# A change to a kernel

A Trainium2 kernel in raw Bass. Each change is traced through the code before it is run; then its result is given, and at the end why.

## The inputs

From the reference program:

~~~python
D_MODEL = 2048
BATCH = 1
SEQ = 256
DEPTH = 2
S5_WIDTH = D_MODEL // 2
S5_GROUP = 16
S5_GROUPS = S5_WIDTH // S5_GROUP
S5_STATE = 64
DA_HEADS = 8
DA_HEAD_DIM = 64
DA_V_DIM = 2 * DA_HEAD_DIM
DA_WIDTH = DA_HEADS * DA_V_DIM
E_IN = 2 * S5_WIDTH + 4 * DA_WIDTH
E_OUT = S5_WIDTH + DA_WIDTH
FOX_HEADS = 16
FOX_HEAD_DIM = D_MODEL // FOX_HEADS
FOX_WIDTH = FOX_HEADS * FOX_HEAD_DIM
O_IN = 4 * FOX_WIDTH + FOX_HEADS
Q_BLOCK = 128
N_EVEN = (DEPTH + 1) // 2
N_ODD = DEPTH // 2
EPS = 1e-6
kernel_name = "hybrid_s5_diffattn_fox_block"
~~~

The reference program's inputs, by name, type and shape:

~~~text
x: float32 [1, 256, 2048]
e_norm: float32 [1, 2048]
e_w_in: float32 [1, 2048, 6144]
e_w_out: float32 [1, 2048, 2048]
s5_lambda_re: float32 [1, 64, 64]
s5_lambda_im: float32 [1, 64, 64]
s5_log_dt: float32 [1, 64]
s5_b_re: float32 [1, 64, 64, 16]
s5_b_im: float32 [1, 64, 64, 16]
s5_c_re: float32 [1, 64, 16, 64]
s5_c_im: float32 [1, 64, 16, 64]
s5_d: float32 [1, 1024]
s5_w_glu: float32 [1, 1024, 1024]
s5_b_glu: float32 [1, 1024]
da_q_norm: float32 [1, 128]
da_k_norm: float32 [1, 128]
da_lambda_q1: float32 [1, 64]
da_lambda_k1: float32 [1, 64]
da_lambda_q2: float32 [1, 64]
da_lambda_k2: float32 [1, 64]
da_out_norm: float32 [1, 128]
o_norm: float32 [1, 2048]
o_w_in: float32 [1, 2048, 8208]
o_b_f: float32 [1, 16]
o_w_out: float32 [1, 2048, 2048]
fox_q_norm: float32 [1, 128]
fox_k_norm: float32 [1, 128]
~~~

## The kernel

This version passes the check below. Parts that the changes do not touch are left out, as marked.

~~~python
from contextlib import ExitStack
import math
import numpy as np
import concourse.bass as bass
from concourse import mybir
F32 = mybir.dt.float32
F32R = mybir.dt.float32r
I32 = mybir.dt.int32
ALU = mybir.AluOpType
ACT = mybir.ActivationFunctionType
AX = mybir.AxisListType
P = 128
T = 256
NT = T // P
D = 2048
KT = D // P
CW = 512
UK = 2
UNITS = KT // UK
RING = 4
# ... lines 21 to 25 left out
NCH = T // HOP
TB = 8
TH = TB // 2
DA_PAIRS = 4
FOX_GROUPS = 4
# ... lines 31 to 46 left out
CH_FOX = CH_OUT0 + D // CW
CH_OUT1 = CH_FOX + 4 * FOX_GROUPS
CH_END = CH_OUT1 + D // CW
# ... lines 50 to 100 left out
def build(nc, d, out_dram):
    ctx = ExitStack()
    with ctx:
# ... lines 104 to 107 left out
        raw = sb("raw", [P, RING, UK * CW])
        wh = sb("wh", [P, RING, UK * CW], F32R)
        wl = sb("wl", [P, RING, UK * CW], F32R)
# ... lines 111 to 116 left out
        res = sb("res", [P, NT, D])
# ... lines 118 to 133 left out
        ident = carve("con", P)
# ... lines 135 to 177 left out
        qk = carve("scr", NT, CW)
        vz = carve("scr", NT, CW)
# ... lines 180 to 195 left out
        x1_st = [carve("scr", NT, CW) for _ in range(2)]
        used["scr"] = main0 + FOX_GROUPS * FOX_HEADS * 3 * P
        sq = carve("scr", 2, CW)
# ... lines 199 to 232 left out
        keep = res.rearrange("p t n -> p (t n)")
# ... lines 234 to 238 left out
        bank = [ctx.enter_context(nc.psum_tensor(f"bank{i}", [P, CW], F32)) for i in range(8)]
        acc = [bank[0:2], bank[2:4]]
        trb, scb, xb, yb = bank[4], bank[5], bank[6], bank[7]
        out0_acc = [[xb, yb], acc[1], acc[0], acc[1]]
        raw_in = [sem(f"raw_in{i}") for i in range(RING)]
        raw_half, hi_half, lo_half, first_half = (sem(n) for n in ("raw_half", "hi_half", "lo_half", "first_half"))
        hi_done = sem("hi_done")
        lo_done = sem("lo_done")
        unit_used = sem("unit_used")
# ... lines 248 to 251 left out
        out_done = sem("out_done")
# ... lines 253 to 278 left out
        x1_done, x1_kept, x1_ps, x1_hi, x1_lo, x1_ssq, r2_done, r2_sum = (sem(n) for n in
            ("x1_done", "x1_kept", "x1_ps", "x1_hi", "x1_lo", "x1_ssq", "r2_done", "r2_sum"))
# ... lines 281 to 297 left out
        def unit_rows(w, kt0, n=UK):
# ... lines 299 to 301 left out
        def _(sp):
            def load(c, j, src):
                dst = raw[:, j % RING, :]
                if isinstance(c, int) and (c, j) == (0, 0):
                    sp.dma_start(dst[:, 0:CW], src[:, 0, :]).then_inc(raw_half, 16)
                    sp.dma_start(dst[:, CW:2 * CW], src[:, 1, :]).then_inc(raw_in[0], 32)
                elif len(src.shape) == 3:
                    sp.dma_start(dst.rearrange("p (k n) -> p k n", k=src.shape[1]), src).then_inc(raw_in[j % RING], 32)
                else:
                    dst = dst.rearrange("p (k b n) -> p k b n", k=UK, b=2)
                    for k in range(UK):
                        sp.dma_start(dst[:, k, :, :], src[:, k, :, :]).then_inc(raw_in[j % RING], 16)
            def chunk(c, cols, rot_kt=0):
                for j in range(UNITS):
                    src = cols(j)
                    if isinstance(c, int):
                        if UNITS * c + j >= RING:
                            sp.wait_ge(lo_done, UNITS * c + j - RING + 1)
                    load(c, j, src)
            w_e, w_eo, w_o, w_oo, w_g = d["e_w_in"][0], d["e_w_out"][0], d["o_w_in"][0], d["o_w_out"][0], d["s5_w_glu"][0]
            def s5_cols(j):
                if c == 0:
                    q = slice(j * UK * P, (j + 1) * UK * P)
                    sp.dma_start(res[:, :, q], d["x"][0].rearrange("(t p) n -> p t n", p=P)[:, :, q]).then_inc(x_in[j], 16)
                return unit_rows(w_e, UK * j)[:, :, CW * c:CW * (c + 1)]
            for c in range(2):
                chunk(CH_S5 + c, s5_cols)
            def pair_cols(w, base, width, j, at):
                v = unit_rows(w, UK * j)[:, :, base:base + 2 * width]
                return v.rearrange("p k (b s) -> p k b s", b=2)[:, :, :, bass.ds(at, 2 * HD)]
            def steps_of(w, base, width, ch, trips):
                for i in range(trips):
                    for c in (0, 1):
                        chunk(ch + 2 * i + c, lambda j: pair_cols(w, base + 2 * width * c, width, j, 2 * HD * i))
            steps_of(w_e, 2 * S5W, S5W, CH_DA, DA_PAIRS)
            for c in (2, 3):
                chunk(CH_Z + c - 2, s5_cols)
            chunk(CH_GLU, lambda j: w_g.rearrange("(k p) n -> p k n", p=P)[:, j:j + 1, :])
            sp.wait_ge(y_ps, DA_PAIRS)
            sp.dma_start(res[:, :, :], d["x"][0].rearrange("(t p) n -> p t n", p=P)).then_inc(res_in, 16)
            for c in range(4):
                chunk(CH_OUT0 + c, lambda j: unit_rows(w_eo, OUT0_KT[j])[:, :, CW * c:CW * (c + 1)])
            for c in range(4):
                chunk(CH_FOX + c, lambda j: unit_rows(w_o, UK * j)[:, :, D * c:D * c + CW])
            with sp.Fori(1, FOX_GROUPS) as i:
                for c in range(4):
                    at = sp.snap(i * CW + D * c)
                    for j in range(UNITS):
                        need = sp.snap(i * FOX_UNITS + (UNITS * (CH_FOX + c) + j - RING + 1))
                        sp.wait_ge(lo_done, need)
                        load(None, j, unit_rows(w_o, UK * j)[:, :, bass.ds(at, CW)])
            for c in range(4):
                chunk(CH_OUT1 + c, lambda j: unit_rows(w_oo, UK * j)[:, :, CW * c:CW * (c + 1)])
            sp.wait_ge(x1_done, 16)
            sp.dma_start(out_dram[0, P:2 * P, 3 * CW:4 * CW], res[:, 1, 3 * CW:4 * CW]).then_inc(out_done, 16)
            sp.wait_ge(out_done, 16 * 5)
        @block.tensor
        def _(pe):
            def unit_ready(c, j):
                pe.wait_ge(lo_done, (c * UNITS) + (j + 1))
            def rows_unit(c, j, left, kts, pair, out=None):
                lh, ll = left
                unit_ready(c, j)
                end = isinstance(c, int) and (c, j) == (CH_END - 1, UNITS - 1)
                order = [(a, t) for a in range(UK) for t in range(NT)]
                if end:
                    order = [(a, t) for t in range(NT) for a in range(UK)]
                for a, t in order:
                    kt = kts[a]
                    w_hi, w_lo = wh[:, j % RING, a * CW:(a + 1) * CW], wl[:, j % RING, a * CW:(a + 1) * CW]
                    first, last = j == 0 and a == 0, j == UNITS - 1 and a == UK - 1
                    o = (out or acc[pair])[t][:, :]
                    l_hi, l_lo = lh[:, kt, t * P:(t + 1) * P], ll[:, kt, t * P:(t + 1) * P]
                    nc.tensor.matmul(o, l_hi, w_hi, start=first, stop=False)
                    nc.tensor.matmul(o, l_hi, w_lo, start=False, stop=False)
                    mm = nc.tensor.matmul(o, l_lo, w_hi, start=False, stop=last)
                    if end and (a, t) == (UK - 1, 0):
                        mm.then_inc(first_half, 1)
                mm.then_inc(unit_used, 1)
            def cols_unit(c, j, right, kt_of, banks, nk, width, late=False):
                rh, rl = right
                if (c, j) != (0, 0):
                    unit_ready(c, j)
                for a in range(nk):
                    kt = kt_of(a)
                    if (c, j) == (0, 0):
                        if a == 0:
                            pe.wait_ge(lo_half, 1)
                        else:
                            unit_ready(c, j)
                    first, last = j == 0 and a == 0, j == UNITS - 1 and a == nk - 1
                    for n in range(width // P):
                        if late and j == 0 and n == 4:
                            chunk_start(1, FREE_FOX)
                        o = banks[n // 2][:, (n % 2) * T:(n % 2 + 1) * T]
                        at = a * width + n * P
                        w_hi, w_lo = wh[:, j % RING, at:at + P], wl[:, j % RING, at:at + P]
                        nc.tensor.matmul(o, w_hi, rh[:, kt, :], start=first and n % 2 == 0, stop=False, skip_group_check=True)
                        nc.tensor.matmul(o, w_hi, rl[:, kt, :], start=False, stop=False, skip_group_check=True)
                        mm = nc.tensor.matmul(o, w_lo, rh[:, kt, :], start=False, stop=last, skip_group_check=True)
                        if late and last and n == 3:
                            mm.then_inc(glu_half, 1)
                mm.then_inc(unit_used, 1)
            def chunk_start(pair, free):
                pe.wait_ge(acc_free[pair], free + 1)
            def qk_turn(a, h):
                if h == 0:
                    pe.wait_ge(qk_ready, 2 * a + 2)
                n = head_no(a, h)
                if a:
                    if h:
                        pe.wait_ge(x_read, 2 * a)
                    else:
                        pe.wait_ge(yt_lo, n)
                else:
                    pe.wait_ge(bc_c, 4)
                o = (trb, yb)[h]
                for b in range(2):
                    for t in range(NT):
                        at = b * T + h * HD
                        mm = nc.tensor.transpose(o[:, b * T + t * P:b * T + (t + 1) * P],
                                                 qk[:, t, at:at + HD], ident)
                mm.then_inc(qkt_ps, 1)
            def scores(a, h, comp):
# ... lines 426 to 433 left out
                for o, t, w in ((0, 1, T), (T, 0, P)):
                    mm = nc.tensor.matmul(scb[:, o:o + w], s_sb[:, 2 * h + comp, t * P:(t + 1) * P],
                                          qkt[:, h, 1, 0:w], start=True, stop=True)
                mm.then_inc(sc_ps, 1)
            def p_turn(a, h):
# ... lines 439 to 444 left out
                for b in range(3):
                    mm = nc.tensor.transpose(trb[:, b * P:(b + 1) * P],
                                             s_sb[:, 2 * h, b * P:(b + 1) * P], ident)
                mm.then_inc(pt_ps, 1)
# ... lines 449 to 461 left out
            def y_turn(a, h):
# ... lines 463 to 467 left out
                for t in range(NT):
                    mm = nc.tensor.transpose(o[:, t * P:(t + 1) * P], y_o[:, h, t, :], ident)
                mm.then_inc(yt_ps, 1)
# ... lines 471 to 484 left out
            def fox_qk_turn(i, h):
# ... lines 486 to 491 left out
                for b, x in enumerate((q_f, k_f)):
                    for t in range(NT):
                        mm = nc.tensor.transpose(trb[:, b * T + t * P:b * T + (t + 1) * P],
                                                 x[:, t, h * HD:(h + 1) * HD], ident)
                mm.then_inc(qkt_ps, 1)
            def fox_scores(i, h):
                pe.wait_ge(qkt_sb, fox_no(i, h) + 1)
                pe.wait_ge(sc_max, fox_score(i, h))
                for o, t, w in ((0, 1, T), (T, 0, P)):
                    mm = nc.tensor.matmul(scb[:, o:o + w], qkt[:, h % 2, 0, t * P:(t + 1) * P],
                                          qkt[:, h % 2, 1, 0:w], start=True, stop=True)
                mm.then_inc(sc_ps, 1)
            def fox_p_turn(i, h):
# ... lines 505 to 509 left out
                for b in range(3):
                    mm = nc.tensor.transpose(trb[:, b * P:(b + 1) * P], s_sb[:, h, b * P:(b + 1) * P], ident)
                mm.then_inc(pt_ps, 1)
            def fox_values(i, h):
# ... lines 514 to 519 left out
                nc.tensor.matmul(yb[:, 0:P], w[:, 2 * P:3 * P], v[0], start=True, stop=True)
                nc.tensor.matmul(yb[:, P:2 * P], w[:, 0:P], v[0], start=True, stop=False)
                nc.tensor.matmul(yb[:, P:2 * P], w[:, P:2 * P], v[1], start=False, stop=True).then_inc(pv_ps, 1)
            def fox_y_turn(i, h):
                pe.wait_ge(y_ready, fox_no(i, h) + 2)
                pe.wait_ge(yt_lo, fox_no(i, h) + 1)
                for t in range(NT):
                    mm = nc.tensor.transpose(xb[:, t * P:(t + 1) * P], y_o[:, h % 2, t, :], ident)
                mm.then_inc(yt_ps, 1)
# ... lines 529 to 542 left out
            def s5_turn(i, k):
# ... lines 544 to 554 left out
                o = (xb, yb)[k % 2]
                for e in range(2):
                    for r in range(2):
                        at = (2 * e + r) * P
                        mm = nc.tensor.transpose(o[:, at:at + P], ba[:, r, 2 * k + e, :], ident)
                mm.then_inc(t_ps, 1)
            def s5_near(i, h):
# ... lines 562 to 565 left out
                o = (xb, yb)[h]
                for e in range(TH):
# ... lines 568 to 571 left out
                    mm = nc.tensor.matmul(o[0:32, at:at + 16], ident[:, 32 * e:32 * e + 32],
                                          diag_d[:, h, :], start=False, stop=True)
                mm.then_inc(near_ps, 1)
            def s5_in_x(i, h):
# ... lines 576 to 579 left out
                o = (xb, yb)[h]
                for e in range(TH):
                    t = TH * h + e
                    for r in range(2):
                        at = r * (TH * NCH) + e * NCH
                        mm = nc.tensor.matmul(o[:, at:at + NCH], xin[:, t, r, :], u4[:, TB * i + t, :], start=True, stop=True)
                mm.then_inc(x_ps, 1)
            def s5_out_near(i):
                pe.wait_ge(x_read, 2 * i + 1)
                pe.wait_ge(near_sb, 2 * i + 2)
                for t in range(TB):
                    nc.tensor.matmul(xb[:, t * NCH:(t + 1) * NCH], near[:, t, :], u4[:, TB * i + t, :],
                                     start=t == 0, stop=False, skip_group_check=True)
            def s5_out_y(i, h):
                pe.wait_ge(h_done, 2 * i + (h + 1))
                if h == 0:
                    pe.wait_ge(ca_done, i + 1)
                for e in range(TH):
                    t = TH * h + e
                    for r in range(2):
                        mm = nc.tensor.matmul(xb[:, t * NCH + 1:(t + 1) * NCH], ca[:, r, t, 32:32 + P],
                                              hst[h][:, r, e * NCH:(e + 1) * NCH - 1], start=False, stop=r == 1,
                                              skip_group_check=True)
                if h:
                    mm.then_inc(y_ps, 1)
            def s5_first_turns(n, s):
                for i in range(DA_PAIRS):
                    for k in range(2):
                        if T_SLOT[k] == s5_at(n, s, i):
                            s5_turn(i, k)
            def beside(n, s, heads):
                s5_first_turns(n, s)
                turns = any(T_SLOT[2] == s5_at(n, s, i) for i in range(DA_PAIRS))
                if not turns:
                    s5(n, s)
                for a, at in heads:
                    attention(a, at)
                if turns:
                    s5(n, s)
            def s5(n, s):
                for i in range(DA_PAIRS):
                    at = s5_at(n, s, i)
                    for k in range(2, 4):
                        if T_SLOT[k] == at:
                            s5_turn(i, k)
                    for h in range(2):
                        if NEAR_SLOT[h] == at:
                            s5_near(i, h)
                    for h in range(2):
                        if X_SLOT[h] == at:
                            s5_in_x(i, h)
                    if YN_SLOT == at:
                        s5_out_near(i)
                    for h in range(2):
                        if Y_SLOT[h] == at:
                            s5_out_y(i, h)
            pe.wait_ge(pool_const, 1)
            pe.wait_ge(rows_in, 16)
            nc.tensor.transpose(xb[:, 0:16], rows_e, ident[0:16, 0:16]).then_inc(prm_ps, 1)
            def tiles(b):
                pe.wait_ge(x_in[b], 16)
                if b >= 2:
                    pe.wait_ge(tile_lo, 2 * (b - 1))
                for e in range(2):
                    for t in range(NT):
                        kt = 2 * b + e
                        mm = nc.tensor.transpose(bank[4 + b % 2][:, e * T + t * P:e * T + (t + 1) * P],
                                                 res[:, t, kt * P:(kt + 1) * P], ident)
                mm.then_inc(tile_ps, 1)
            def parameters():
                pe.wait_ge(par_in, 16 * 12)
                pe.wait_ge(prm_ld, 1)
                nc.tensor.transpose(xb[:, 64:96], lamr_r, ident[0:GP, 0:GP])
                nc.tensor.transpose(xb[:, 96:128], lami_r, ident[0:GP, 0:GP])
                nc.tensor.transpose(xb[:, 160:197], rows, ident[0:37, 0:37])
                pe.wait_ge(prm_rows, 1)
                nc.tensor.transpose(xb[:, 128:160], ldt_r.rearrange("p a b -> p (a b)"), ident[0:GP, 0:GP])\
                    .then_inc(prm_ps, 1)
            def c_turn(k):
                if k == 0:
                    pe.wait_ge(c_twice, 1)
                    pe.wait_ge(prm_ang, 1)
                    pe.wait_ge(rbc_done, 1)
                for e in range(CT // 2):
                    a = CT // 2 * (k % 2) + e
                    mm = nc.tensor.transpose(bank[4 + k][:, e * P:(e + 1) * P],
                                             c_n[:, k // 2, a, :, :].rearrange("p g n -> p (g n)"), ident)
                mm.then_inc(c_ps_in, 1)
            def warm(n):
                for k in range(n):
                    nc.tensor.transpose(yb[:, 0:P], ident, ident)
            for b in range(TLEAD):
                tiles(b)
                if b == 0:
                    warm(6)
            for c in range(2):
                chunk_start(c, 0)
                for j in range(UNITS):
                    if c == 0:
                        pe.wait_ge(tile_lo, UK * (j + 1))
                    cols_unit(CH_S5 + c, j, (xh, xl), lambda a: UK * j + a, acc[c], UK, CW)
                    if c == 0 and j + TLEAD < UNITS:
                        tiles(j + TLEAD)
                    if c == 1 and j == 1:
                        pe.wait_ge(diag_done, 1)
                        nc.tensor.matmul(yb[:, 0:T], ones, rbc, start=True, stop=True).then_inc(rbc_ps, 1)
                    if c == 1 and j == 2:
                        parameters()
            def step(i, first):
                for c in range(2):
                    chunk_start(c, i + FREE_DA)
                    for j in range(UNITS):
                        s = c * UNITS + j
                        rows_unit(2 * i + (CH_DA + c), j, (xh, xl), (UK * j, UK * j + 1), c)
                        beside(i, s, ([] if first else [(i - 1, s)]) + [(i, s - 2 * UNITS)])
                        if first and 3 <= s < UNITS - 1:
                            c_turn(s - 3)
            for i in range(DA_PAIRS):
                step(i, i == 0)
            for c in range(2):
                chunk_start(c, FREE_Z)
                for j in range(UNITS):
                    cols_unit(CH_Z + c, j, (xh, xl), lambda a: UK * j + a, acc[c], UK, CW)
                    beside(DA_PAIRS, c * UNITS + j, [(DA_PAIRS - 1, c * UNITS + j)])
            glu_banks = [acc[0][0], acc[0][1], acc[1][0], acc[1][1]]
            pe.wait_ge(s5_lo, DA_PAIRS)
            chunk_start(0, FREE_FOX)
            for j in range(UNITS):
                cols_unit(CH_GLU, j, (yh, yl), lambda a: j, glu_banks, 1, S5W, late=True)
            def x1_turn(n):
                pe.wait_ge(x1_done, 2 * (n + 1))
                if n == 0:
                    pe.wait_ge(yt_lo, 2 * DA_PAIRS + 1)
                for b in range(2):
                    o = bank[4 + 2 * (n % 2) + b]
                    if n >= 2:
                        pe.wait_ge(x1_lo, 4 * (n - 2) + 2 * b + 2)
                    for e in range(2):
                        for t in range(NT):
                            at = (2 * b + e) * P
                            mm = nc.tensor.transpose(o[:, e * T + t * P:e * T + (t + 1) * P],
                                                     x1_st[n % 2][:, t, at:at + P], ident)
                    mm.then_inc(x1_ps, 1)
            for n in range(4):
                if n:
                    pe.wait_ge(glu_sig, CT)
                if n == 3:
                    pe.wait_ge(x1_done, 4)
                for j in range(UNITS):
                    if n == 0 and j == 0:
                        pe.wait_ge(yt_lo, 2 * DA_PAIRS + 1)
                    if n == 0 and j >= 4:
                        pe.wait_ge(glu_lo, OUT0_KT[j] + UK)
# ... lines 733 to 736 left out
            def fox_gates():
                pe.wait_ge(wf_lo, 1)
                for kt in range(KT):
                    for x, first, last in ((xh, kt == 0, False), (xl, False, kt == KT - 1)):
                        mm = nc.tensor.matmul(yb[0:32, 0:T], wf2[:, kt, :], x[:, kt, :], start=first, stop=last)
                mm.then_inc(f_ps, 1)
            def fox_turn():
                pe.wait_ge(f_sbuf, 1)
                for t in range(NT):
                    mm = nc.tensor.transpose(yb[:, 400 + 32 * t:432 + 32 * t], f_sb[:, t * P:(t + 1) * P], ident[0:32, 0:32])
                mm.then_inc(f_tps, 1)
            def fox_sums():
                pe.wait_ge(f_ls, 1)
                nc.tensor.matmul(yb[:, 64:80], upto, ls[:, 0, :], start=True, stop=True)
                nc.tensor.matmul(yb[:, 80:96], ones, ls[:, 0, :], start=True, stop=False)
                nc.tensor.matmul(yb[:, 80:96], upto, ls[:, 1, :], start=False, stop=True)
                nc.tensor.matmul(yb[0:16, 128:256], ls[:, 0, :], upto, start=True, stop=True)
                nc.tensor.matmul(yb[0:16, 256:384], ls[:, 0, :], ones, start=True, stop=False)
                nc.tensor.matmul(yb[0:16, 256:384], ls[:, 1, :], upto, start=False, stop=True)\
# ... lines 756 to 768 left out
            for c in range(4):
                if c < 2:
                    pe.wait_ge(x1_done, 6 + 2 * c)
                else:
                    chunk_start(c % 2, FREE_FOX + 1)
                for j in range(UNITS):
# ... lines 775 to 777 left out
                    rows_unit(CH_FOX + c, j, (xh, xl), (UK * j, UK * j + 1), c % 2)
                    side(s)
                    fox_early(0, s)
            with pe.Fori(1, FOX_GROUPS) as i:
                for c in range(4):
                    chunk_start(c % 2, 2 * i + (FREE_FOX + c // 2))
                    for j in range(UNITS):
                        s = c * UNITS + j
                        rows_unit(4 * i + (CH_FOX + c), j, (xh, xl), (UK * j, UK * j + 1), c % 2)
                        fox_late(i - 1, s, LATE_PV, LATE_PT, LATE_YT)
                        fox_early(i, s)
            for n in range(4):
                if n < 2:
                    chunk_start(n, FREE_OUT1)
                else:
                    pe.wait_ge(x1_done, 8 + 2 * (n - 1))
                for j in range(UNITS):
# ... lines 795 to 798 left out
                    rows_unit(CH_OUT1 + n, j, (yh, yl), (UK * j, UK * j + 1), n % 2)
                    if n == 0:
                        fox_late(FOX_GROUPS - 1, j, OUT1_PV, OUT1_PT, OUT1_YT)
        def split_hi(act, c, j):
# ... lines 803 to 805 left out
            act.wait_ge(unit_used, c * UNITS + (j - RING + 2)) if not (isinstance(c, int) and c * UNITS + j < RING) else None
# ... lines 807 to 814 left out
        def _(act):
# ... lines 816 to 838 left out
            def squares(t):
                nc.scalar.activation(junk, res[:, t, :], ACT.Square, accum_out=ssq[:, t:t + 1]).then_inc(ssq_done, 1)
# ... lines 841 to 846 left out
            nc.scalar.activation(wh[:, 0, 0:CW], raw[:, 0, 0:CW], ACT.Copy).then_inc(hi_half, 1)
            act.wait_ge(raw_in[0], 32)
            nc.scalar.activation(wh[:, 0, CW:2 * CW], raw[:, 0, CW:2 * CW], ACT.Copy).then_inc(hi_done, 1)
# ... lines 850 to 852 left out
            def chunk_tokens(half, k):
                act.wait_ge(acc_free[half], 2)
                s, q = k // 4, k % 4
                src = uz[32 * q:32 * q + 32, 4 * half:4 * half + 4, :].rearrange("p k (c s) -> p k c s", s=HOP)
                dst = u4[32 * s:32 * s + 32, 16 * half:16 * half + 16, :].rearrange("p (k q) c -> p k q c", q=4)
# ... lines 858 to 860 left out
            def c_out(k):
                act.wait_ge(c_ps_in, k + 1)
                for g in range(2):
                    at = slice(64 * g, 64 * g + 64)
# ... lines 865 to 868 left out
            def table(k):
                half = slice(TB * k, TB * k + TB)
                act.wait_ge(tab_ang, k + 1)
                nc.scalar.activation(cos_t[:, half, :], sin_t[:, half, :], ACT.Abs).then_inc(tab_abs, 1)
                nc.scalar.activation(sin_t[:, half, :], sin_t[:, half, :], ACT.Sin, scale=SIN_SCALE)
                act.wait_ge(tab_abs, k + 1)
                nc.scalar.activation(cos_t[:, half, :], cos_t[:, half, :], ACT.Sin, scale=-SIN_SCALE, bias=half_pi)\
                    .then_inc(tab_done, 1)
            def s5_turned(i, k):
# ... lines 878 to 880 left out
                nc.scalar.activation(xin[:, 2 * k:2 * k + 2, :, :].rearrange("p i r n -> p (i r n)"), (xb, yb)[k % 2][:, :],
                                     ACT.Copy).then_inc(xin_sb, 1)
            def s5_near(i, h):
# ... lines 884 to 887 left out
                src = (xb, yb)[h][0:32, 0:256].rearrange("p (i k c) -> p i k c", i=TH, k=HOP)
# ... lines 889 to 894 left out
            def s5_pad(i, r):
# ... lines 896 to 898 left out
                for g in range(2):
                    at = slice(64 * g, 64 * g + 64)
# ... lines 901 to 976 left out
            def qk_out(i):
                act.wait_ge(unit_used, i * (2 * UNITS) + (UNITS * (CH_DA + 1) + 1))
                if not (isinstance(i, int) and i == 0):
                    act.wait_ge(qkt_ps, i * 2)
                nc.scalar.activation(qk[:, 0, :], acc[0][0][:, :], ACT.Copy, scale=r_tok[:, 0:1])
                nc.scalar.activation(qk[:, 1, :], acc[0][1][:, :], ACT.Copy, scale=r_tok[:, 1:2]).then_inc(acc_free[0], 1)
# ... lines 983 to 991 left out
            def v_out_of(i):
                act.wait_ge(unit_used, i * (2 * UNITS) + (UNITS * (CH_DA + 2) + 1))
                if not (isinstance(i, int) and i == 0):
                    act.wait_ge(y_ready, i * 2 + 1)
                for t in range(NT):
                    ins = nc.scalar.activation(vz[:, t, 0:T], acc[1][t][:, 0:T], ACT.Copy, scale=r_tok[:, t:t + 1])
                ins.then_inc(v_out, 1)
            def z_out(i):
                act.wait_ge(v_out, i + 1)
                for t in range(NT):
                    ins = nc.scalar.activation(vz[:, t, T:2 * T], acc[1][t][:, T:2 * T], ACT.Silu, scale=r_tok[:, t:t + 1])
                ins.then_inc(acc_free[1], 1)
            def qkt_out(a, h):
                act.wait_ge(qkt_ps, head_no(a, h) + 1)
                o = (trb, yb)[h]
# ... lines 1007 to 1066 left out
            def fox_out(i, c):
                x, r = (q_f, k_f, v_f, z_f)[c], r2_tok
                act.wait_ge(unit_used, i * FOX_UNITS + (UNITS * (CH_FOX + c + 1) + 1))
# ... lines 1070 to 1077 left out
                for t in range(NT):
                    ins = nc.scalar.activation(x[:, t, :], acc[c % 2][t][:, :], ACT.Silu if c == 3 else ACT.Copy,
# ... lines 1080 to 1155 left out
            for n in range(CT):
                if n == 0:
                    act.wait_ge(glu_half, 1)
                if n == 4:
                    act.wait_ge(unit_used, UNITS * (CH_GLU + 1) + 1)
                nc.scalar.activation(glu_s[:, n, :], acc[n // 4][n // 2 % 2][:, n % 2 * T:(n % 2 + 1) * T],
# ... lines 1162 to 1169 left out
            def x1_keep(n):
                for t in range(NT):
                    act.wait_ge(x1_done, 2 * n + t + 1)
# ... lines 1173 to 1185 left out
            def side(s):
                if s == 0:
                    x1_up(3)
                if s == 2:
                    act.wait_ge(wf_in, 16)
                    nc.scalar.activation(wf2[:, :, 0:16], wf, ACT.Copy).then_inc(wf_hi, 1)
                if s == 8:
                    act.wait_ge(f_ps, 1)
                    nc.scalar.activation(f_sb, yb[0:32, 0:T], ACT.Copy).then_inc(f_sbuf, 1)
                if s == 10:
                    act.wait_ge(f_z, 1)
                    nc.scalar.activation(lsa, ls, ACT.Abs).then_inc(f_abs, 1)
                    act.wait_ge(f_abs, 1)
                    nc.scalar.activation(lsa, lsa, ACT.Exp, scale=-1.0).then_inc(f_abs, 1)
                if s == 11:
                    act.wait_ge(f_exp1, 1)
                    nc.scalar.activation(lsa, lsa, ACT.Ln).then_inc(f_ln, 1)
                if s == 13:
                    act.wait_ge(c_ps, 1)
                    nc.scalar.activation(c_sb, yb[:, 64:96].rearrange("p (a b) -> p a b", a=2), ACT.Copy).then_inc(c_done, 1)
                    nc.scalar.mul(nct, yb[0:16, 128:384], -1.0).then_inc(c_done, 1)
                if s == 13:
                    act.wait_ge(c_done, 2)
                    act.wait_ge(x1_kept, 4)
                    act.dma_start(decay_rows, nct).then_inc(rows_out, 16)
                if s == 14:
                    act.wait_ge(rows_out, 16)
                if s in (14, 18, 22, 26):
                    n = (s - 14) // 4
                    heads = slice(FOX_HEADS * n, FOX_HEADS * (n + 1))
                    act.dma_start(decay[:, heads, 0:T], decay_rows[heads, :].rearrange("(a h) t -> a h t", a=1)
                                  .to_broadcast([P, FOX_HEADS, T])).then_inc(decay_in[n], 16)
            for s in range(FOX_UNITS):
                split_hi(act, CH_FOX + s // UNITS, s % UNITS + LEAD)
                fox_early(0, s)
                side(s)
            with act.Fori(1, FOX_GROUPS) as i:
                for s in range(FOX_UNITS):
                    split_hi(act, 4 * i + (CH_FOX + s // UNITS), s % UNITS + LEAD)
                    fox_late(i - 1, s, LATE_PT, LATE_YT)
                    fox_early(i, s)
            for n in range(4):
                for j in range(UNITS):
                    if UNITS * (CH_OUT1 + n) + j + LEAD < UNITS * CH_END:
                        split_hi(act, CH_OUT1 + n, j + LEAD)
                    if n == 0:
                        fox_late(FOX_GROUPS - 1, j, OUT1_PT, OUT1_YT)
                if n < 3:
                    act.wait_ge(x1_done, 8 + 2 * (n + 1))
                    act.dma_start(out_dram[0, :, n * CW:(n + 1) * CW].rearrange("(t p) n -> p t n", p=P),
                                  res[:, :, n * CW:(n + 1) * CW]).then_inc(out_done, 16)
            act.wait_ge(x1_done, 15)
            act.dma_start(out_dram[0, 0:P, 3 * CW:4 * CW], res[:, 0, 3 * CW:4 * CW]).then_inc(out_done, 16)
        @block.vector
        def _(dve):
            def link(ins):
                dve_link.inc(ins)
                dve.wait_ge(dve_link.sem, dve_link.value())
            v = nc.vector
            v.memset(half_pi, 0.5 * math.pi)
            v.memset(magic, MAGIC)
            link(v.memset(eps, EPS))
            for k, first in enumerate((yt_lo, y_ready, acc_free[0], acc_free[1], unit_used)):
                v.memset(junk1[:, k:k + 1], 0.0).then_inc(first, 1)
            v.memset(expo, -0.5).then_inc(slopes, 1)
            def tiles_low(b):
                dve.wait_ge(tile_hi, 2 * b + 2)
                for e in range(2):
                    kt = 2 * b + e
                    v.scalar_tensor_tensor(out=xl[:, kt, :], in0=bank[4 + b % 2][:, e * T:(e + 1) * T],
                                           scalar=e_col[:, kt:kt + 1], in1=xh[:, kt, :].bitcast(F32),
                                           op0=ALU.mult, op1=ALU.subtract).then_inc(tile_lo, 1)
            tiles_low(0)
            for half, done, then in ((0, hi_half, lo_half), (1, hi_done, lo_done)):
                at = slice(half * CW, (half + 1) * CW)
                dve.wait_ge(done, 1)
                v.tensor_tensor(wl[:, 0, at], raw[:, 0, at], wh[:, 0, at].bitcast(F32), ALU.subtract).then_inc(then, 1)
            tiles_low(1)
            for j in range(1, LEAD):
                split_lo(dve, 0, j)
            def diagonal():
                dve.wait_ge(r_done, 1)
                dve.wait_ge(pool_const, 1)
                for t in range(NT):
                    ins = v.tensor_scalar(rbc[:, t * P:(t + 1) * P], ident, r_tok[:, t:t + 1], None, ALU.mult)
                ins.then_inc(diag_done, 1)
            def rbc_out():
                dve.wait_ge(rbc_ps, 1)
                v.tensor_copy(rbc, yb[:, 0:T]).then_inc(rbc_done, 1)
            lr, li, ldt, dt, lrdt, th, n, a, b, _, turn, sn, cs, ab, den, t1, t2, kr, ki, nr = prm
            def angles_ready():
                dve.wait_ge(prm_ld, 2)
                v.tensor_copy(lr, xb[:, 64:96])
                v.tensor_copy(li, xb[:, 96:128])
                v.tensor_copy(ldt, xb[:, 128:160]).then_inc(prm_ang, 1)
            def turns():
                dve.wait_ge(prm_ang, 1)
                dve.wait_ge(prm_exp, 1)
                link(v.memset(phc[:, :, GP:GP + 2], 0.0))
                v.tensor_tensor(lrdt, lr, dt, ALU.mult).then_inc(prm_ang, 1)
                link(v.tensor_tensor(th, li, dt, ALU.mult))
                link(v.tensor_scalar(n, th, 1.0 / TWO_PI, MAGIC, ALU.mult, ALU.add))
                link(v.tensor_scalar(n, n, -MAGIC, None, ALU.add))
                link(v.scalar_tensor_tensor(out=a, in0=n, scalar=-PI_A, in1=th, op0=ALU.mult, op1=ALU.add))
# ... lines 1290 to 1346 left out
            def gains():
# ... lines 1348 to 1351 left out
                v.tensor_reduce(ident16, ident.rearrange("p (a h) -> p h a", h=16), AX.X, ALU.add)
                link(v.tensor_reduce(quarter, ident.rearrange("p (a h) -> p a h", h=16), AX.X, ALU.add))
                v.tensor_reduce(of_group, quarter.rearrange("p (q g) -> p g q", g=2), AX.X, ALU.add).then_inc(group_done, 1)
                link(v.memset(g_half, 0.0))
                for c in range(2):
                    rows_of = slice(64 * c, 64 * c + 64)
# ... lines 1358 to 1368 left out
            def angles(k, part):
                batch = slice(TB * k, TB * k + TB)
# ... lines 1371 to 1385 left out
            def s5_far(i, r):
# ... lines 1387 to 1391 left out
                a_ = slice(TB * i, TB * i + TB)
# ... lines 1393 to 1406 left out
            def s5_powers(i, r):
                a_ = slice(TB * i, TB * i + TB)
# ... lines 1409 to 1418 left out
                for g in range(2):
                    at = slice(64 * g, 64 * g + 64)
# ... lines 1421 to 1432 left out
            def tables_of(i, h):
                at = slice(TB * i + TH * h, TB * i + TH * h + TH)
                return [x[:, at, :].rearrange("p (r i) c -> p r (i c)", r=1).to_broadcast([P, 2, TH * NCH])
                        for x in (cos_t, sin_t)]
            def rotate_in(i, h):
# ... lines 1438 to 1445 left out
                x = (xb, yb)[h][:, :].rearrange("p (r n) -> p r n", r=2)
# ... lines 1447 to 1468 left out
            def s5_low(i):
                dve.wait_ge(s5_hi, i + 1)
                at = slice(2 * i, 2 * i + 2)
# ... lines 1472 to 1496 left out
            def cols_out(c, at):
                dve.wait_ge(unit_used, UNITS * (c + 1) + 1)
                for half in range(2):
                    o = acc[c % 2][half][:, :].rearrange("p (a t) -> p a t", a=2)
                    ins = v.tensor_tensor(uz[:, at + 2 * half:at + 2 * half + 2, :], o,
# ... lines 1502 to 1517 left out
            def qk_squares(i, t):
                n = CW // 64
# ... lines 1520 to 1524 left out
            def qk_norm(i, t):
                n = CW // 64
# ... lines 1527 to 1619 left out
            def fox_head_out(i, h):
# ... lines 1621 to 1626 left out
                for t in range(NT):
                    ins = v.scalar_tensor_tensor(out=y_o[:, h % 2, t, :], in0=yb[:, t * P:(t + 1) * P],
# ... lines 1629 to 1676 left out
            for n in range(4):
# ... lines 1678 to 1688 left out
                dve.wait_ge(unit_used, UNITS * (CH_OUT0 + n + 1) + 1)
# ... lines 1690 to 1695 left out
                for t in range(NT):
                    v.tensor_tensor(x1_st[n % 2][:, t, :], res[:, t, n * CW:(n + 1) * CW], out0_acc[n][t][:, :], ALU.add)\
                        .then_inc(x1_done, 1)
            dve.wait_ge(x1_ssq, 8)
            v.tensor_reduce(ssr, ss1, AX.X, ALU.add).then_inc(r2_sum, 1)
            def side(s):
                if s == 0:
                    x1_low(3)
                if s == 2:
                    dve.wait_ge(wf_hi, 1)
                    v.tensor_tensor(wf2[:, :, 16:32], wf, wf2[:, :, 0:16].bitcast(F32), ALU.subtract).then_inc(wf_lo, 1)
                if s == 9:
                    dve.wait_ge(f_tps, 1)
                    dve.wait_ge(r2_done, 1)
                    for part in range(2):
                        for t in range(NT):
                            at = 400 + 32 * t + 16 * part
                            ins = v.scalar_tensor_tensor(out=ls[:, t, :], in0=yb[:, at:at + 16], scalar=r2_tok[:, t:t + 1],
                                                         in1=ls[:, t, :] if part else bf, op0=ALU.mult, op1=ALU.add)
                        if part == 0:
                            link(ins)
                    ins.then_inc(f_z, 1)
                if s == 10:
                    dve.wait_ge(f_abs, 2)
                    v.tensor_scalar(lsa, lsa, 1.0, None, ALU.add).then_inc(f_exp1, 1)
                if s == 12:
                    dve.wait_ge(f_ln, 1)
                    link(v.tensor_scalar(ls, ls, 0.0, None, ALU.min))
                    v.tensor_tensor(ls, ls, lsa, ALU.subtract).then_inc(f_ls, 1)
            for s in range(FOX_UNITS):
                split_lo(dve, CH_FOX + s // UNITS, s % UNITS + LEAD)
                fox_early(0, s)
                side(s)
            dve.wait_ge(decay_done, FOX_GROUPS * FOX_HEADS)
            with dve.Fori(1, FOX_GROUPS) as i:
                dve_link.enter(i - 1, FOX_LINKS)
                for s in range(FOX_UNITS):
                    split_lo(dve, 4 * i + (CH_FOX + s // UNITS), s % UNITS + LEAD)
                    fox_late(i - 1, s, LATE_PV, LATE_YT)
                    fox_early(i, s)
            dve_link.leave(FOX_GROUPS - 1)
            for n in range(4):
                for j in range(UNITS):
                    if UNITS * (CH_OUT1 + n) + j + LEAD < UNITS * CH_END:
                        split_lo(dve, CH_OUT1 + n, j + LEAD)
                    if n == 0:
                        fox_late(FOX_GROUPS - 1, j, OUT1_PV, OUT1_YT)
                if n == 3:
                    dve.wait_ge(first_half, 1)
                else:
                    dve.wait_ge(unit_used, UNITS * (CH_OUT1 + n + 1) + 1)
                if n == 0:
                    dve.wait_ge(x1_kept, 4)
                for t in range(NT):
                    if n == 3 and t == 1:
                        dve.wait_ge(unit_used, UNITS * (CH_OUT1 + n + 1) + 1)
                    at = res[:, t, n * CW:(n + 1) * CW]
                    v.tensor_tensor(at, at, acc[n % 2][t][:, :], ALU.add).then_inc(x1_done, 1)
        @block.gpsimd
        def _(pool):
            g = nc.gpsimd
            def link(ins):
                pool_link.inc(ins)
                pool.wait_ge(pool_link.sem, pool_link.value())
            link(g.memset(ident, 0.0))
            link(g.affine_select(out=ident, in_=ident, compare_op=ALU.not_equal, fill=1.0, base=0,
                                 pattern=[[-1, P]], channel_multiplier=1))
            g.memset(ones, 1.0).then_inc(pool_const, 1)
            link(g.iota(pint.bitcast(I32), pattern=[[0, 1]], base=0, channel_multiplier=1))
            link(g.iota(iot[:, 0:NCH].bitcast(I32), pattern=[[HOP, NCH]], base=0, channel_multiplier=0))
            g.tensor_copy(steps, iot[:, 0:NCH].bitcast(I32)).then_inc(steps_done, 1)
            link(g.memset(later, 1.0))
            link(g.memset(later[:, 0:1], 0.0))
            g.memset(ba, 0.0).then_inc(zeros, 1)
            link(g.iota(iot[:, T:2 * T].bitcast(I32), pattern=[[-1, T]], base=P, channel_multiplier=1))
            link(g.iota(iot[:, 2 * T:2 * T + P].bitcast(I32), pattern=[[-1, P]], base=0, channel_multiplier=1))
            link(g.tensor_copy(dist, iot[:, T:2 * T + P].bitcast(I32)))
            link(g.memset(mask, 0.0))
            link(g.memset(upto, 1.0))
            for o, w, base in ((0, T, P), (T, P, 0)):
                for m, fill in ((dist, FAR), (mask, -FAR)):
                    link(g.affine_select(out=m[:, o:o + w], in_=m[:, o:o + w], compare_op=ALU.is_ge, fill=fill,
                                         base=base, pattern=[[-1, w]], channel_multiplier=1))
            g.affine_select(out=upto, in_=upto, compare_op=ALU.is_ge, fill=0.0,
                            base=0, pattern=[[1, P]], channel_multiplier=-1).then_inc(pool_const, 1)
            pool.wait_ge(ssq_done, 2)
            pool.wait_ge(slopes, 1)
            link(g.tensor_scalar(ssq, ssq, 1.0 / D, EPS, ALU.mult, ALU.add))
            g.tensor_tensor(r_tok, ssq, expo[:, 0:2], ALU.pow).then_inc(r_done, 1)
            def qk_norm(i, t):
                n = CW // 64
                pool.wait_ge(qk_ss, i * NT + (t + 1))
                at = slice(t * n, (t + 1) * n)
                g.tensor_tensor(rnn[:, at], ssn[:, at], expo[:, at], ALU.pow).then_inc(qk_rn, 1)
            def fox_norm(i, b, t):
                m = 4 * (2 * b + t)
                pool.wait_ge(qk_ss, 4 * i + (2 * DA_PAIRS + 2 * b + t + 1))
                link(g.tensor_tensor(rnn[:, m:m + 4], ssn[:, m:m + 4], expo[:, m:m + 4], ALU.pow))
                x = (q_f, k_f)[b][:, t, :].rearrange("p (s e) -> p s e", e=HD)
                rn = rnn[:, m:m + 4].rearrange("p (s e) -> p s e", e=1)
                g.tensor_tensor(x, x, rn.to_broadcast([P, 4, HD]), ALU.mult).then_inc(qk_ready, 1)
            def out_norm(a, h):
                pool.wait_ge(pv_ssq, head_no(a, h) + 1)
                link(g.tensor_tensor(sso[:, 2 * h:2 * h + 2], sso[:, 2 * h:2 * h + 2], eps, ALU.add))
                g.tensor_tensor(rno[:, 2 * h:2 * h + 2], sso[:, 2 * h:2 * h + 2], expo[:, 0:2], ALU.pow).then_inc(pv_rn, 1)
            def step(i):
# ... lines 1802 to 1816 left out
            for n in range(4):
                pool.wait_ge(x1_done, 2 * (n + 1))
                for t in range(NT):
                    ins = g.tensor_copy(res[:, t, n * CW:(n + 1) * CW], x1_st[n % 2][:, t, :])
# ... lines 1821 to 1843 left out
def kernel(**inputs):
# ... lines 1845 to 1854 left out
    out = nc.dram_tensor("out_dram", (1, T, D), F32, kind="ExternalOutput").ap()
    build(nc, args, out)
    r = _run(nc, [arrays], core_ids=[0])
    return r.results[0]["out_dram"]
~~~

## The check

Each version is built for the chip and then run in the instruction-level simulator with its race detector on. The run must end, and the outputs must be finite and agree with the reference within bounds. A version can fail by a data race, a semaphore race, a deadlock, NaN or inf, wrong values, a read of memory that it has not written, or a refusal by the build. The simulator fills memory that was never written with NaN and refuses most reads of bytes that still belong to an earlier tile. The race detector takes semaphore waits and drains, with what follows from them, as order. Queue order serves between TensorE's matmuls and transposes, except in the row-tile case below; on another engine it does not order a compute instruction's write after an earlier compute instruction's read, whatever the distance. It also counts as data races, when nothing orders them, two engines on one PSUM bank and 32-partition quadrant, reads included; two matmuls from different row tiles of one tiling mode into one bank and quadrant; and two Pool instructions in which different Q7 cores both read or both write the same 16 partitions, the cores being counted from each operand's start partition. A wait on an engine's compute instruction covers its earlier compute instructions. Most reads of SBUF or PSUM bytes last written under another tensor's name are refused, padding included.

## Change 1, to the kernel above

~~~diff
--- before.py
+++ after.py
@@ -352,9 +352,9 @@
                         load(None, j, unit_rows(w_o, UK * j)[:, :, bass.ds(at, CW)])
             for c in range(4):
                 chunk(CH_OUT1 + c, lambda j: unit_rows(w_oo, UK * j)[:, :, CW * c:CW * (c + 1)])
-            sp.wait_ge(x1_done, 16)
-            sp.dma_start(out_dram[0, P:2 * P, 3 * CW:4 * CW], res[:, 1, 3 * CW:4 * CW]).then_inc(out_done, 16)
-            sp.wait_ge(out_done, 16 * 5)
+            sp.wait_ge(x1_done, 17)
+            sp.dma_start(out_dram[0, P:2 * P, 3 * CW + T:4 * CW], res[:, 1, 3 * CW + T:4 * CW]).then_inc(out_done, 16)
+            sp.wait_ge(out_done, 16 * 6)
         @block.tensor
         def _(pe):
             def unit_ready(c, j):
@@ -372,6 +372,15 @@
                     first, last = j == 0 and a == 0, j == UNITS - 1 and a == UK - 1
                     o = (out or acc[pair])[t][:, :]
                     l_hi, l_lo = lh[:, kt, t * P:(t + 1) * P], ll[:, kt, t * P:(t + 1) * P]
+                    if end and (a, t) == (UK - 1, 1):
+                        for half in range(2):
+                            n = slice(half * T, (half + 1) * T)
+                            nc.tensor.matmul(o[:, n], l_hi, w_hi[:, n], start=False, stop=False, skip_group_check=True)
+                            nc.tensor.matmul(o[:, n], l_hi, w_lo[:, n], start=False, stop=False, skip_group_check=True)
+                            mm = nc.tensor.matmul(o[:, n], l_lo, w_hi[:, n], start=False, stop=half == 1, skip_group_check=True)
+                            if half == 0:
+                                mm.then_inc(first_half, 1)
+                        continue
                     nc.tensor.matmul(o, l_hi, w_hi, start=first, stop=False)
                     nc.tensor.matmul(o, l_hi, w_lo, start=False, stop=False)
                     mm = nc.tensor.matmul(o, l_lo, w_hi, start=False, stop=last)
@@ -1236,6 +1245,8 @@
                                   res[:, :, n * CW:(n + 1) * CW]).then_inc(out_done, 16)
             act.wait_ge(x1_done, 15)
             act.dma_start(out_dram[0, 0:P, 3 * CW:4 * CW], res[:, 0, 3 * CW:4 * CW]).then_inc(out_done, 16)
+            act.wait_ge(x1_done, 16)
+            act.dma_start(out_dram[0, P:2 * P, 3 * CW:3 * CW + T], res[:, 1, 3 * CW:3 * CW + T]).then_inc(out_done, 16)
         @block.vector
         def _(dve):
             def link(ins):
@@ -1748,7 +1759,14 @@
                     dve.wait_ge(x1_kept, 4)
                 for t in range(NT):
                     if n == 3 and t == 1:
-                        dve.wait_ge(unit_used, UNITS * (CH_OUT1 + n + 1) + 1)
+                        for half in range(2):
+                            if half == 0:
+                                dve.wait_ge(first_half, 2)
+                            else:
+                                dve.wait_ge(unit_used, UNITS * (CH_OUT1 + n + 1) + 1)
+                            at = res[:, 1, n * CW + half * T:n * CW + (half + 1) * T]
+                            v.tensor_tensor(at, at, acc[n % 2][1][:, half * T:(half + 1) * T], ALU.add).then_inc(x1_done, 1)
+                        continue
                     at = res[:, t, n * CW:(n + 1) * CW]
                     v.tensor_tensor(at, at, acc[n % 2][t][:, :], ALU.add).then_inc(x1_done, 1)
         @block.gpsimd
~~~

### Trace

1. The diff, hunk by hunk.
   - sync: the last store waits `x1_done` 17 rather than 16 and covers columns 3*CW+T..4*CW of token tile 1. The final wait is `16 * 6`.
   - tensor, `rows_unit`: for `end` and (a, t) == (1, 1), three matmuls of width 512 become six of width 256. `first_half` is incremented after the first three.
   - scalar: a new wait `x1_done` 16, and a new store of `res[:, 1, 3*CW:3*CW+T]`.
   - vector: for n == 3, t == 1, one add becomes two adds of 256 columns. They are gated by `first_half` 2 and by the old `unit_used` value.

2. Matmul order in the last unit. `end` holds for c = CH_END-1, j = 7, and the order is (a,t) = (0,0), (1,0), (0,1), (1,1). At (1,0) the old line `if end and (a, t) == (UK - 1, 0)` raises `first_half` to 1. At (1,1) the new branch runs half 0, `mm.then_inc(first_half, 1)` makes 2, then half 1 runs and `continue` leaves the loop. `mm` is then half 1's last matmul, so `mm.then_inc(unit_used, 1)` sits on the final write. Each instruction carries one increment, and the `unit_used` total is unchanged.

3. Are sums kept? Half 0 takes output columns 0..255 with weight columns `w_hi[:, n]`, half 1 takes 256..511. `w_hi` at a = 1 is already the slice CW..2*CW of the slot, so `n` indexes inside it. `start=False` everywhere leaves the written bits set by the earlier matmuls at j = 0, a = 0. The three products hi*hi, hi*lo and lo*hi are all present per half. `stop` is False on half 0; the Trainium skill's PSUM page says the stop flag has no observable effect on the chip and that a synchronised read of a partial sum is allowed. Values are complete for half 0 after its third matmul.

4. `x1_done` counts. The out0 phase adds 2 per n for four n, so 8. The final phase adds 2 for n = 0, 1, 2, so 14, then t = 0 gives 15. The new halves give 16 and 17. Scalar waits 15 for tile 0, then 16 for the first half; sync waits 17. All increments come from vector adds in queue order, so each value has one meaning. The earlier waits (8 + 2*(n+1), at most 14) are unaffected.

5. `out_done` counts. Scalar issues three stores in the loop, then one, then the new one: 5. Sync adds one: 6. The final wait is 96 = 16*6 and needs every store in full, so neither a deadlock nor an early pass arises. The columns 0..T and T..CW of tile 1 cover its 512 columns with no overlap, because T = 256 and CW = 512.

6. Operand legality. The new adds have one PSUM input and one SBUF input and write fp32 SBUF in place, as before, at 256 columns. Starts are multiples of four bytes. The new matmuls start at partition 0 with 128 output partitions. The bytes of `res` and of the weights have the same writers as before.

7. `first_half` on the vector side. `dve.wait_ge(first_half, 1)` precedes t = 0. At that time the tensor engine may run on at (0,1) and (1,1), but t = 0 reads `acc[1][0]`, which is bank 2, while those matmuls write `acc[1][1]`, bank 3. That early read is in another bank and is clean.

8. The same question for the new gate: what does the tensor engine do once `first_half` reaches 2? With n = 3, `acc[n % 2][1]` is `acc[1][1]`, since `acc = [bank[0:2], bank[2:4]]`, thus bank 3. Vector passes `dve.wait_ge(first_half, 2)` and reads `acc[n % 2][1][:, 0:256]`: bank 3, bytes 0..1023, all 128 partitions. Tensor has no wait after the increment; it goes straight on to the three half 1 matmuls writing `o[:, 256:512]`: bank 3, bytes 1024..2047, all 128 partitions. A [P, 512] fp32 tensor is 2 KiB, exactly one bank, so both halves lie in it.

9. Does anything order the vector read against those three matmuls? Read before write would need a tensor wait on `x1_done` 16; the branch has none. Write before read would need vector to wait `unit_used`; that wait stands only in `half == 1`, after the half 0 add is issued. The preceding vector add (t = 0) may delay the read in time, but it is no semaphore edge. The disjoint columns do not help: the Trainium skill's PSUM page states that two engines on the same bank and 32-partition quadrant collide even at disjoint columns, and asks for guarding by bank, not address. The check counts such a pair as a data race.

10. The other new vector add, half 1, waits the last `unit_used` value, which covers all earlier matmuls, so it is ordered after them.

11. Forecast: sums, counts, stores and termination all hold. The half 0 add reading bank 3 has no order against the half 1 matmuls writing bank 3 in the same four quadrants. That pair is unordered on every schedule, so the race detector should report a PSUM bank conflict there, and no other fault comes ahead of it.

Verdict before the run: it fails with a data race (chance of passing: 4 in 100).

### Result

The version failed with a data race.

~~~text
PsumBankConflict: PSUM bank conflict (core 0): DVE READ(bank3) and the earlier PE WRITE(bank3) both use PSUM bank 3, partitions 0-31, and nothing orders them: the earlier instruction is PE instruction #4839 and engine DVE is only synchronized with PE instructions through #4836.
Prior Instruction I-5432 :  PE Matmult out=[dt.float32@bank3_set+256:[[512, 128], [1, 256]]] in=[dt.float32r@wh_set+3840:[[4096, 128], [1, 256]], dt.float32r@yl_set+3968:[[4096, 128], [1, 128]]] start_tensor_calc=False stop_tensor_calc=True tile_size=(128, 128) tile_position=(0, 0)  update:S[unit_used]++1
Current Instruction I-8991 : DVE TensorTensor wait:S[first_half]>=2 out=[dt.float32@res_set+3584:[[4096, 128], [1, 256]]] in=[dt.float32@res_set+3584:[[4096, 128], [1, 256]], dt.float32@bank3_set:[[512, 128], [1, 256]]] op=AluOpType.add  update:S[x1_done]++1
~~~

## Trying a fix

Steps 8 and 9 found this fault. The message's PE #4839, which updates `unit_used`, is the last half 1 matmul at `bank3_set+256`; the DVE add that waits `first_half` >= 2 reads columns 0..255 of bank 3 and is synchronized only through #4836, the last half 0 matmul. Half 1 needs a bank of its own.

~~~diff
--- before.py
+++ after.py
@@ -373,11 +373,12 @@
                     o = (out or acc[pair])[t][:, :]
                     l_hi, l_lo = lh[:, kt, t * P:(t + 1) * P], ll[:, kt, t * P:(t + 1) * P]
-                    if end and (a, t) == (UK - 1, 1):
+                    if isinstance(c, int) and c == CH_END - 1 and t == 1:
                         for half in range(2):
                             n = slice(half * T, (half + 1) * T)
-                            nc.tensor.matmul(o[:, n], l_hi, w_hi[:, n], start=False, stop=False, skip_group_check=True)
-                            nc.tensor.matmul(o[:, n], l_hi, w_lo[:, n], start=False, stop=False, skip_group_check=True)
-                            mm = nc.tensor.matmul(o[:, n], l_lo, w_hi[:, n], start=False, stop=half == 1, skip_group_check=True)
-                            if half == 0:
+                            o_n = (o, scb)[half][:, n]
+                            nc.tensor.matmul(o_n, l_hi, w_hi[:, n], start=first, stop=False)
+                            nc.tensor.matmul(o_n, l_hi, w_lo[:, n], start=False, stop=False)
+                            mm = nc.tensor.matmul(o_n, l_lo, w_hi[:, n], start=False, stop=last)
+                            if end and a == UK - 1 and half == 0:
                                 mm.then_inc(first_half, 1)
                         continue
@@ -1766,5 +1767,6 @@
                                 dve.wait_ge(unit_used, UNITS * (CH_OUT1 + n + 1) + 1)
                             at = res[:, 1, n * CW + half * T:n * CW + (half + 1) * T]
-                            v.tensor_tensor(at, at, acc[n % 2][1][:, half * T:(half + 1) * T], ALU.add).then_inc(x1_done, 1)
+                            o = (acc[n % 2][1], scb)[half]
+                            v.tensor_tensor(at, at, o[:, half * T:(half + 1) * T], ALU.add).then_inc(x1_done, 1)
                         continue
                     at = res[:, t, n * CW:(n + 1) * CW]
~~~

For the whole last chunk, tile 1 keeps columns 0..255 in bank 3 and 256..511 in `scb`, bank 5, each with its own start and stop. Nothing writes bank 3 after `first_half` reaches 2, and all semaphore totals stay. The new risk is an older user of `scb`; its scores belong to the fox groups, and the tensor wait `x1_done` 12 follows the vector engine's fox work. Scalar reads, likely none, would be covered through the weight splits. A pass is expected. Chance of passing: 92 in 100.

The patched version passed the check.

The pass bears out the separate banks: the fault is cured without a new wait, and both early stores stay. The price is bank 5 held through the last chunk and 48 extra matmuls where the change added 3. The patched version was not run on a chip. "its scores belong to the fox groups" is incomplete: `scores(a, h, comp)` also writes `scb`. Its readers stand on left-out lines, so "likely none" was a guess.

## Why change 1 failed

The rule stands in the check's text and in the Trainium skill's page on PSUM: two engines on one bank and quadrant conflict where nothing orders their accesses, disjoint columns included. Before the change, the tile 1 add waited for the last `unit_used`, and the early tile 0 add read another bank.

A chip would be exposed too: the page measures `PSUM_COLLISION`, status 1004, when the accesses overlap in time, and mostly wrong data for the colliding reader (not run for this kernel).

The trace in hindsight. Step 8 decided it, with step 9 showing that no wait orders the pair; both hold. The first run reports only the conflict, so it left steps 4 and 5, on counts and termination, untested. The patched version keeps those counts, `first_half` 2, `x1_done` 17 and `out_done` 96, and passes. The count of 8 in step 4 rests on the out0 loop, whose add is printed though lines around it are left out.

To carry over. When an accumulator's evacuation is split to start earlier, check whether the producer's remaining writes fall in the same PSUM bank and 32-partition quadrant as the early read with no wait ordering the two; disjoint columns do not separate two engines.
